# A change to a kernel

A Trainium2 kernel in raw Bass. Each change is traced through the code before it is run; then its result is given, and at the end why.

## The inputs

From the reference program:

~~~python
D_MODEL = 1024
BATCH = 1
SEQ = 512
DEPTH = 1
DEC_BATCH = 1
DEC_SEQ = 32
PAST_LEN = 512
CHUNK = 64
MIX_WIDTH = D_MODEL
WIDTH_A = MIX_WIDTH // 2
WIDTH_B = MIX_WIDTH - WIDTH_A
IN_COLS = 3 * WIDTH_A + 2 * WIDTH_B
CONV_A = 3
CONV_B = 31
N_KEYS = 128
N_EXPERTS = N_KEYS * N_KEYS
PEER_HEADS = 8
PEER_TOPK = 16
D_KEY = 128
PEER_BLOCK = 128
EPS = 1e-6
kernel_name = 'hymba_style_conv_hybrid_peer_stream_step'
_drawn_inputs = setup_inputs
def setup_inputs(seed: int = 0) -> dict:
    key = jax.random.key(seed)
    ks = jax.random.split(key, 20)
    f32 = jnp.float32
    def nrm(k, shape, scale):
        return jax.random.normal(k, shape, f32) * scale
    def gain(k, shape):
        return 1.0 + 0.05 * jax.random.normal(k, shape, f32)
    return {
        'x_prompt': nrm(ks[0], (BATCH, SEQ, D_MODEL), 1.0),
        'x_sample': nrm(ks[1], (DEC_BATCH, DEC_SEQ, D_MODEL), 1.0),
        'cache_conv_a': nrm(ks[2], (DEPTH, DEC_BATCH, CONV_A - 1, WIDTH_A), 1.0),
        'cache_conv_b': nrm(ks[3], (DEPTH, DEC_BATCH, CONV_B - 1, WIDTH_B), 1.0),
        'norm_mix_g': gain(ks[4], (DEPTH, D_MODEL)),
        'w_in': nrm(ks[5], (DEPTH, D_MODEL, IN_COLS), D_MODEL ** -0.5),
        'conv_a_w': nrm(ks[6], (DEPTH, CONV_A, WIDTH_A), CONV_A ** -0.5),
        'conv_b_w': nrm(ks[7], (DEPTH, CONV_B, WIDTH_B), CONV_B ** -0.5),
        'conv_b_b': nrm(ks[8], (DEPTH, WIDTH_B), 0.02),
        'conv_norm_g': gain(ks[9], (DEPTH, WIDTH_B)),
        'conv_norm_b': nrm(ks[10], (DEPTH, WIDTH_B), 0.02),
        'out_norm_a_g': gain(ks[11], (DEPTH, WIDTH_A)),
        'out_norm_b_g': gain(ks[12], (DEPTH, WIDTH_B)),
        'w_out': nrm(ks[13], (DEPTH, MIX_WIDTH, D_MODEL), MIX_WIDTH ** -0.5),
        'norm_ffn_g': gain(ks[14], (DEPTH, D_MODEL)),
        'w_q': nrm(ks[15], (DEPTH, D_MODEL, PEER_HEADS * 2 * D_KEY), D_MODEL ** -0.5),
        'sub_keys': nrm(ks[16], (DEPTH, PEER_HEADS, 2, N_KEYS, D_KEY), D_KEY ** -0.5),
        'u_experts': nrm(ks[17], (DEPTH, N_EXPERTS, D_MODEL), D_MODEL ** -0.5),
        'v_experts': nrm(ks[18], (DEPTH, N_EXPERTS, D_MODEL), PEER_HEADS ** -0.5),
        'final_norm_g': gain(ks[19], (D_MODEL,)),
    }
def setup_inputs(seed=0):
    import zlib
    import numpy as np
    out = dict(_drawn_inputs(seed))
    spreads = {}
    factors = {'conv_norm_b': 3.316}
    for name, (base, spread) in spreads.items():
        noise = np.random.default_rng([zlib.crc32(name.encode()), seed]).standard_normal(out[name].shape)
        drawn = base * np.exp(spread * noise) if base else spread * noise
        out[name] = __import__('jax').numpy.asarray(drawn.astype(out[name].dtype))
    for name, factor in factors.items():
        out[name] = (out[name] * factor).astype(out[name].dtype)
    return out
~~~

## The kernel

This version passes the check below. Parts that the changes do not touch are left out, as marked.

~~~python
from contextlib import ExitStack
import concourse.bass as bass
from concourse import mybir
F32 = mybir.dt.float32
F32R = mybir.dt.float32r
U32 = mybir.dt.uint32
I32 = mybir.dt.int32
F16 = mybir.dt.float16
ALU = mybir.AluOpType
ACT = mybir.ActivationFunctionType
AX_X = mybir.AxisListType.X
P = 128
D = 1024
KC = D // P
T_PROMPT, T_SAMPLE = 512, 32
T = T_PROMPT + T_SAMPLE
HALF = T // 2
WIDTH = 512
WC = WIDTH // P
TAPS_A, TAPS_B = 3, 31
HIST_A, HIST_B = TAPS_A - 1, TAPS_B - 1
PAD_A = 2 * HIST_A + T
PAD_B = 2 * HIST_B + T
HEADS, TOPK, NKEYS = 8, 16, 128
# ... lines 25 to 32 left out
RING = 4
N_IN, N_OUT, N_Q = 5 * WC, KC, 2 * HEADS
# ... lines 35 to 42 left out
FIRST_OUT = N_IN
FIRST_Q = FIRST_OUT + N_OUT
# ... lines 45 to 52 left out
PACKED = GATHERED - P
PACKED_AT = T - PACKED
PARTS = P // PACKED
# ... lines 56 to 58 left out
BATCH = 4
# ... lines 60 to 69 left out
DOTS_DENSE = (0, 8) + 6 * (11,)
DOTS_PACKED = 8
DOTS_A_GROUP = 5
DOTS_EARLY = sum(DOTS_FIRST) + sum(DOTS_DENSE) + DOTS_PACKED
DOTS_BEFORE = DOTS_EARLY + GTS * DOTS_A_GROUP
# ... lines 75 to 80 stand in the diff
def sums_until(v):
    return SLOTS * (min(max(v + 1, FIRST_SUM), LAST_SUM) - FIRST_SUM) // (LAST_SUM - FIRST_SUM)
FIRST_FETCH = FIRST_Q + 7
DOTS_AT = ((0, 0), (6, 0), (9, 4), (14, 14), (24, 22), (72, 88), (78, DOTS_EARLY),
           (N_Q + RING * U_BEFORE, DOTS_EARLY), (N_Q + RING * (U_BEFORE + GTS), DOTS_BEFORE), (N_Q + N_U - 2, SLOTS),
# ... lines 86 to 101 left out
CACHE_A = WC * 2 * HIST_A
N_CACHE = CACHE_A + WC * 2 * HIST_B
def build(nc, stream, x_t, params, sub_keys, u_rows, v_rows, final_g, y_dense, y_rows, caches):
    gates_dram = nc.dram_tensor("gates_dram", (GTS, P, NKEYS, GT), F32, kind="Internal").ap()
    acts_dram = nc.dram_tensor("acts_dram", (N_U // QUARTER, P, QUARTER * DENSE), F32, kind="Internal").ap()
    with ExitStack() as ctx:
        def sb_in(stack, name, shape, dt=F32):
            return stack.enter_context(nc.sbuf_tensor(name, shape, dt))
        def sb(name, shape, dt=F32):
            return sb_in(ctx, name, shape, dt)
        def sem(name):
            return ctx.enter_context(nc.semaphore(name))
# ... lines 114 to 116 left out
        mov_hi = sb_in(moving, "mov_hi", [P, KC, T], F32R)
        mov_lo = sb_in(moving, "mov_lo", [P, KC, T], F32R)
# ... lines 119 to 128 left out
        w_hi = sb("w_hi", [P, RING, KC * P], F32R)
        w_lo = sb("w_lo", [P, RING, KC * P], F32R)
        ones = sb("ones", [P, P])
        eps = sb("eps", [P, 1])
# ... lines 133 to 142 left out
        std = sb("std", [P, T])
        rstd = sb("rstd", [P, T])
        cache_out = sb("cache_out", [P, N_CACHE])
        mixer = ExitStack()
        proj = sb_in(mixer, "proj", [P, N_IN, T])
        pad_a = sb_in(mixer, "pad_a", [P, WC, PAD_A])
        pad_b = sb_in(mixer, "pad_b", [P, WC, PAD_B])
        conv = sb_in(mixer, "conv", [P, PAD_B])
        nrm = sb_in(mixer, "nrm", [P, KC, T])
        sq = sb_in(mixer, "sq", [P, KC, T])
# ... lines 153 to 179 left out
        first_copy = sb("first_copy", [P, 1])
# ... lines 181 to 211 left out
        ps_unit = ctx.enter_context(nc.psum_tensor("ps_unit", [P, 4, 512], F32))
# ... lines 213 to 217 left out
        hi_made = sem("hi_made")
        lo_made = sem("lo_made")
        low_made = sem("low_made")
        unit_done = sem("unit_done")
        act_took = sem("act_took")
# ... lines 223 to 226 left out
        sq_made = sem("sq_made")
        out_half_done = sem("out_half_done")
        late_out_done = sem("late_out_done")
        hid_made = sem("hid_made")
        sum_done = sem("sum_done")
# ... lines 232 to 237 stand in the diff
        mov_hi_made = sem("mov_hi_made")
        mov_lo_made = sem("mov_lo_made")
        low_odd_made = sem("low_odd_made")
        in_scaled = sem("in_scaled")
        sigmoid_made = sem("sigmoid_made")
        pool_step = sem("pool_step")
# ... lines 244 to 249 stand in the diff
        scaled_b = sem("scaled_b")
        silu_made = sem("silu_made")
        cache_made = sem("cache_made")
        cache_saved = sem("cache_saved")
# ... lines 254 to 297 left out
        def par_col(name, i, n=1):
            return par[:, PARAMS[name] + i:PARAMS[name] + i + n]
        def halves(ap):
            return ap.rearrange("p (a b) -> p a b", a=2)
        def half(ap, a):
            return ap[:, a * HALF:(a + 1) * HALF]
# ... lines 304 to 316 left out
        def wait_split(engine, lap, j, by_dve):
            if by_dve:
                engine.wait_ge(low_made, RING * (lap - LOW_LAP) + j + 1)
            else:
                engine.wait_ge(hi_made, RING * lap + j + 1)
                engine.wait_ge(lo_made, RING * lap + j + 1)
        def unit_psum(j):
            return ps_unit[:, 2 * (j % 2):2 * (j % 2) + 2, 0:HALF]
        def sum_psum(pair_of_banks):
            return ps_misc[:, 2 * pair_of_banks:2 * pair_of_banks + 2, 0:HALF]
        def tap_product(c, k):
            at = (k + TAPS_A * (c % 2)) * PAD_A
            return nrm[:].rearrange("p k t -> p (k t)")[:, at:at + HIST_A + T]
# ... lines 330 to 335 stand in the diff
                if not (isinstance(lap, int) and lap == 0):
                    wait_split(sp, lap - 1, j, by_dve)
                src = stream[bass.ds(RING * lap + j, 1)].rearrange("a p n -> p (a n)")
                sp.dma_start(raw[:, j, :], src).then_inc(raw_in[j], 16)
# ... lines 340 to 410 left out
        def _(pool):
            nc.gpsimd.memset(ones[:], 1.0).then_inc(consts_made, 1)
            nc.gpsimd.memset(eps[:], EPS).then_inc(consts_made, 1)
# ... lines 414 to 418 left out
            def split_low(lap, j):
                pool.wait_ge(raw_in[j], 16 * (lap + 1))
                pool.wait_ge(hi_made, RING * lap + j + 1)
                if not (isinstance(lap, int) and lap == 0):
                    pool.wait_ge(unit_done, RING * (lap - 1) + j + 1)
                nc.gpsimd.tensor_tensor(w_lo[:, j, :], raw[:, j, :], w_hi[:, j, :].bitcast(F32),
                                        ALU.subtract).then_inc(lo_made, 1)
            steps = [0]
            def step(ins):
                ins.then_inc(pool_step, 1)
                steps[0] += 1
                pool.wait_ge(pool_step, steps[0])
            def times(out, a, b):
                return nc.gpsimd.tensor_tensor(out, a, b, ALU.mult)
            def plus(out, a, b):
                return nc.gpsimd.tensor_tensor(out, a, b, ALU.add)
            rstd_2 = std[:]
            pool.wait_ge(lo_made, 1)
            split_low(0, 1)
            for u in range(N_IN):
                if u == 0:
# ... lines 440 to 452 stand in the diff
                    continue
                h, cc, b = (proj[:, 2 * WC + 3 * c + n] for n in range(3))
                if part == 1:
                    step(times(h, h, rstd_2))
                    pool.wait_ge(pads_ready, 1)
                    times(pad_a[:, c, HIST_A:HIST_A + T_PROMPT], h[:, 0:T_PROMPT], cc[:, 0:T_PROMPT])
# ... lines 459 to 464 stand in the diff
                    plus(taps[0], taps[0], taps[1]).then_inc(pool_step, 1)
                    steps[0] += 2
                    pool.wait_ge(pool_step, steps[0])
                    plus(h[:, 0:T_PROMPT], taps[0][:, 0:T_PROMPT], taps[2][:, 0:T_PROMPT])
                    step(plus(h[:, T_PROMPT:T], taps[0][:, HIST_A + T_PROMPT:], taps[2][:, HIST_A + T_PROMPT:]))
                    times(h, h, b).then_inc(ya_made, 1)
# ... lines 471 to 483 left out
            for u in range(N_IN + 1, FIRST_U):
# ... lines 485 to 487 left out
                if u == FIRST_Q + 2:
                    for a in range(2):
                        if a == 1:
                            split_low(u // RING, u % RING)
                        for k in range(1, KC, 2):
                            pool.wait_ge(mov_hi_made, (2 + a) * KC + k + 1)
# ... lines 494 to 499 left out
                if u == FIRST_OUT + RING:
                    for c in range(1, WC):
                        pool.wait_ge(sq_made, SQ_X + 2 * WC + c + 1)
                        ins = plus(sq[:, 0], sq[:, 0], sq[:, c])
                        if c < WC - 1:
                            step(ins)
                    ins.then_inc(silu_added, 1)
            for u in range(FIRST_U, RING * LOW_LAP):
                split_low(u // RING, u % RING)
                while fetched < fetched_by(u):
                    fetch(fetched)
                    fetched += 1
            for n in range(fetched, 2 * SLOTS):
# ... lines 513 to 530 stand in the diff
                        pe.wait_ge(sq_made, n_sq + k + 1)
                    for a in range(2):
                        last = nc.tensor.matmul(sum_psum(to)[:, a, :], ones[:], src(k)[:, a * HALF:(a + 1) * HALF],
                                                start=(k == 0), stop=(k == chunks - 1))
                    if k == chunks - 1:
                        last.then_inc(sum_done, 1)
            def total(squares, n, last_made, to, halves_of=(0, 1)):
                for src, last_one in ((squares[:, 0], False), (squares[:, KC - 1], True)):
# ... lines 539 to 545 left out
                last.then_inc(sum_done, 1)
            def first_units():
                def passes(j, w, m, k, first=False, last=False):
                    for a in range(2):
                        ins = nc.tensor.matmul(unit_psum(j)[:, a, :], w[:, j, k * P:(k + 1) * P], half(m[:, k], a),
                                               start=first, stop=last)
                    return ins
                pe.wait_ge(hi_made, 1)
                for k in range(KC):
                    pe.wait_ge(mov_hi_made, k + 1)
                    passes(0, w_hi, mov_hi, k, first=(k == 0))
                    if k > 0:
                        if k == 1:
                            pe.wait_ge(lo_made, 1)
                        passes(0, w_lo, mov_hi, k - 1)
                    pe.wait_ge(mov_lo_made, k + 1)
                    passes(0, w_hi, mov_lo, k)
                passes(0, w_lo, mov_hi, KC - 1, last=True).then_inc(unit_done, 1)
                pe.wait_ge(hi_made, 2)
                for k in range(KC):
                    passes(1, w_hi, mov_hi, k, first=(k == 0))
                    passes(1, w_hi, mov_lo, k)
                pe.wait_ge(lo_made, 2)
# ... lines 569 to 575 stand in the diff
            def square_sum(src, made, n, last_one):
                pe.wait_ge(made, n)
                for a in range(2):
                    ins = nc.tensor.matmul(sum_psum(0)[:, a, :], ones[:], half(src, a), start=not last_one, stop=last_one)
                if last_one:
                    ins.then_inc(sum_done, 1)
            pe.wait_ge(consts_made, 2)
            for n in range(WARM_UP):
                nc.tensor.matmul(unit_psum(0)[:, 0, 0:P], ones[:], ones[:], start=True, stop=True)
            first_units()
# ... lines 586 to 595 stand in the diff
                u = FIRST_OUT + group * WC + n
                pe.wait_ge(hi_made, u + 1)
                pe.wait_ge(lo_made, u + 1)
                for o in range(2):
                    q = KC * group + 2 * n + o
                    if q in (2, 3):
                        pe.wait_ge(std_made, 5 - q)
                    elif q > 3:
                        pe.wait_ge(dve_took, q - 3 if q < 6 else q - 1)
                    out = out_psum(q)
                    for k in range(WC):
                        if ready and o == 0:
                            pe.wait_ge(mov_hi_made, ready + k + 1)
                            pe.wait_ge(mov_lo_made, ready + k + 1)
                        for m, (w, mov) in enumerate(((w_hi, mov_hi), (w_hi, mov_lo), (w_lo, mov_hi))):
                            for a in range(2):
                                at = (WC * o + k) * P
                                last = nc.tensor.matmul(out[:, a, :], w[:, j, at:at + P],
# ... lines 614 to 633 stand in the diff
            pe.wait_ge(lo_made, FIRST_Q)
            for a in range(2):
                for o in range(2):
                    if a == 0:
                        pe.wait_ge(dve_took, OUTPUTS - 3 + o)
                    for k in range(WC):
                        for m, (w, mov) in enumerate(((w_hi, mov_hi), (w_hi, mov_lo), (w_lo, mov_hi))):
                            at = (WC * o + k) * P
                            last = nc.tensor.matmul(unit_psum(o)[:, a, :], w[:, RING - 1, at:at + P],
                                                    half(mov[:, WC + k], a),
                                                    start=(k == 0 and m == 0), stop=(k == WC - 1 and m == 2))
                    last.then_inc(unit_done if a and o else late_out_done, 1)
            total(sq, 2, (sq_made, SQ_H + KC), 0, (0,))
# ... lines 647 to 658 stand in the diff
                                    pe.wait_ge(low_odd_made, (a * KC + k) // 2 + 1)
# ... lines 660 to 670 stand in the diff
                    pe.wait_ge(scores_took, head)
                for side in range(2):
                    for t, at in enumerate(TILE_AT):
                        nc.tensor.matmul(ps_misc[:, t // 2, (t % 2) * 256 + side * P:(t % 2) * 256 + side * P + P],
                                         q_ring[:, 2 * s + side, at:at + P], keys[:, 2 * head + side, :],
                                         start=True, stop=True)
                    part, at = (head % PARTS) * PACKED, (head // PARTS) * 2 * NKEYS + side * NKEYS
                    last = nc.tensor.matmul(ps_misc[part:part + PACKED, 2, at:at + NKEYS],
# ... lines 679 to 684 stand in the diff
            for bank in (0, 2):
                for k in range(KC):
                    if bank == 2:
                        pe.wait_ge(packed_copied, 1)
                    tokens = nrm[:, k, DENSE:PACKED_AT] if bank == 0 else x_copies[:, k].rearrange("p g t -> p (g t)")
                    last = nc.tensor.transpose(ps_misc[:, bank + k // 4, (k % 4) * P:(k % 4 + 1) * P], tokens, ident[:])
                last.then_inc(rows_turned, 1)
            def q_unit(n):
                u = FIRST_Q + n
                pe.wait_ge(hi_made, u + 1)
                pe.wait_ge(lo_made, u + 1)
                for a in range(2):
                    if n == 2:
                        pe.wait_ge(act_took, N_IN + 1)
                    elif a == 0:
                        pe.wait_ge(q_half_took, n - 2)
                    else:
                        pe.wait_ge(act_took, N_IN + n)
# ... lines 703 to 707 left out
                    last.then_inc(unit_done if a else q_half_done, 1)
# ... lines 709 to 739 left out
            def turn(n):
                for t in range(DTILES):
                    src = (ij, gate_parts)[n // 2][:, n % 2, t].rearrange("p h k -> p (h k)")
# ... lines 743 to 787 left out
            def value_unit(lap, j, opening=False):
# ... lines 789 to 802 left out
                last.then_inc(unit_done, 1)
# ... lines 804 to 819 left out
        def _(act):
            def split_high(lap, j):
                lap, j = lap + j // RING, j % RING
                act.wait_ge(raw_in[j], 16 * (lap + 1))
                if not (isinstance(lap, int) and lap == 0):
                    act.wait_ge(unit_done, RING * (lap - 1) + j + 1)
                nc.scalar.activation(w_hi[:, j, :], raw[:, j, :], ACT.Copy).then_inc(hi_made, 1)
# ... lines 827 to 835 stand in the diff
            act.wait_ge(params_in, 16)
            for k in range(KC):
                if k == 1:
                    split_high(0, 0)
                act.wait_ge(x_in[k * XQ // KC], 16)
                nc.scalar.activation(mov_hi[:, k], hid[:, k], ACT.Copy,
                                     scale=par_col("mix_g", k)).then_inc(mov_hi_made, 1)
            nc.scalar.activation(sum_psum(1), halves(hid[:, 0]), ACT.Square).then_inc(sq_made, 1)
            split_high(0, 1)
            for k in range(1, KC):
                nc.scalar.activation(sq[:, k], hid[:, k], ACT.Square).then_inc(sq_made, 1)
# ... lines 847 to 850 left out
            def gates_of(c):
                act.wait_ge(in_scaled, 2 * c + 1)
                nc.scalar.activation(proj[:, 2 * c + 1], proj[:, 2 * c + 1], ACT.Sigmoid).then_inc(sigmoid_made, 1)
            def taps_of(c):
                act.wait_ge(pad_a_made, c + 1)
                for k in range(TAPS_A):
                    last = nc.scalar.activation(tap_product(c, k), pad_a[:, c, k:k + HIST_A + T], ACT.Copy,
                                                scale=par_col("conv_a_w", c * TAPS_A + k))
                last.then_inc(taps_made, 1)
            def squares_a(c):
                act.wait_ge(ya_made, c + 1)
                nc.scalar.activation(sq[:, WC + c], proj[:, 2 * WC + 3 * c], ACT.Square).then_inc(sq_made, 1)
            def group_high(c, src, gain):
                nc.scalar.activation(mov_hi[:, c], src, ACT.Copy, scale=gain).then_inc(mov_hi_made, 1)
            for u in range(N_IN):
                c, part = (u - 2 * WC) // 3, (u - 2 * WC) % 3
                if 0 < u < N_IN - 1:
# ... lines 868 to 896 stand in the diff
                act.wait_ge(scaled_b, c + 1)
                nc.scalar.activation(proj[:, 2 * c + 1], proj[:, 2 * c], ACT.Silu, bias=par_col("conv_norm_b", c),
                                     scale=par_col("conv_norm_g", c)).then_inc(silu_made, 1)
            split_high(first_out + 1, 0)
            for c in range(WC):
                act.wait_ge(silu_made, c + 1)
                nc.scalar.activation(sq[:, c], proj[:, 2 * c + 1], ACT.Square).then_inc(sq_made, 1)
# ... lines 904 to 906 left out
            act.wait_ge(rstd_made, 3)
# ... lines 908 to 910 left out
            for n in range(KC):
                if n in (2, 4):
                    split_high(FIRST_Q // RING, n // 2 - 1)
                if n < KC - 2:
                    act.wait_ge(dve_took, KC + n + 1)
                    nc.scalar.activation(sq[:, n], hid[:, n], ACT.Square).then_inc(sq_made, 1)
            for a in range(2):
                for n in (KC - 2, KC - 1):
                    act.wait_ge(hid_made, n - (KC - 2) + 2 * a + 1)
                    nc.scalar.activation(half(sq[:, n], a), half(hid[:, n], a), ACT.Square).then_inc(sq_made, 1)
            act.wait_ge(rstd_made, 4)
            for a in range(2):
                act.wait_ge(sum_done, 6 + a)
                nc.scalar.activation(half(std[:], a), sum_psum(0)[:, a, :], ACT.Sqrt, bias=eps[:],
                                     scale=1.0 / D).then_inc(std_made, 1)
# ... lines 926 to 998 left out
            def gate_group(tg):
                s = tg % 2
                for j in range(RING):
                    def between():
                        if j == 0 and tg > 1:
                            act.wait_ge(g_saved[s], 16 * (tg // 2))
                        take_gates(tg, s, 2 * j)
                        take_gates(tg, s, 2 * j + 1)
# ... lines 1007 to 1031 left out
            for v in range(N_V):
# ... lines 1033 to 1039 left out
                if v == LAST_SUM + 2:
                    act.wait_ge(row_sum_made, 1)
                    nc.scalar.activation(row_std[:, 0:1], row_sum[:, 0:1], ACT.Sqrt, bias=eps[:],
                                         scale=1.0 / D).then_inc(row_std_made, 1)
                if v == LAST_SUM + 7:
                    act.wait_ge(row_sum_made, 2)
                    nc.scalar.activation(row_std[0:PACKED, 1:2], row_sum[0:PACKED, 1:2], ACT.Sqrt, bias=eps[0:PACKED],
                                         scale=1.0 / D).then_inc(row_std_made, 1)
            for t in range(DTILES - 1):
# ... lines 1049 to 1052 left out
                nc.scalar.activation(tile_std[:, t:t + 1], tile_sum[:, t:t + 1], ACT.Sqrt, bias=eps[:],
                                     scale=1.0 / D).then_inc(tile_std_made, 1)
# ... lines 1055 to 1061 left out
            nc.scalar.activation(tile_std[:, t:t + 1], tile_sum[:, t + 1:t + 2], ACT.Sqrt, bias=last_bias[:],
                                 scale=1.0 / D).then_inc(tile_std_made, 1)
# ... lines 1064 to 1066 left out
        def _(dve):
            count = {"n": 0, "loop": 0}
            def step(ins):
                ins.then_inc(dve_step, 1)
                count["n"] += 1
            def settle():
                dve.wait_ge(dve_step, count["n"] + count["loop"])
# ... lines 1074 to 1077 left out
            def mov_low(n0, k, src, gain):
                dve.wait_ge(mov_hi_made, n0 + 1)
                nc.vector.scalar_tensor_tensor(out=mov_lo[:, k], in0=src, scalar=gain, in1=mov_hi[:, k].bitcast(F32),
                                               op0=ALU.mult, op1=ALU.subtract).then_inc(mov_lo_made, 1)
            def add_square(squares, k, n_sq=None):
                if n_sq:
                    dve.wait_ge(sq_made, n_sq)
                settle()
                ins = nc.vector.tensor_tensor(squares[:, 0], squares[:, 0], squares[:, k], ALU.add)
                if k == KC - 2:
# ... lines 1088 to 1096 stand in the diff
            nc.vector.tensor_copy(pad_a[:, :, HIST_A + T_PROMPT:2 * HIST_A + T_PROMPT],
                                  par_col("hist_a", 0, WC * HIST_A).rearrange("p (c n) -> p c n", c=WC))
            nc.vector.tensor_copy(pad_b[:, :, HIST_B + T_PROMPT:2 * HIST_B + T_PROMPT],
                                  par_col("hist_b", 0, WC * HIST_B).rearrange("p (c n) -> p c n", c=WC)
                                  ).then_inc(pads_ready, 1)
            for k in range(KC):
                dve.wait_ge(x_in[k * XQ // KC], 16)
                mov_low(k, k, hid[:, k], par_col("mix_g", k))
                if k == 0:
                    dve.wait_ge(raw_in[0], 16)
                    dve.wait_ge(hi_made, 1)
                    nc.vector.tensor_tensor(w_lo[:, 0, :], raw[:, 0, :], w_hi[:, 0, :].bitcast(F32),
                                            ALU.subtract).then_inc(lo_made, 1)
            for k in range(1, KC - 1):
                dve.wait_ge(sq_made, k + 1)
                settle()
                out = sum_psum(1) if k < KC - 2 else halves(sq[:, 0])
                ins = nc.vector.tensor_tensor(out, sum_psum(1), halves(sq[:, k]), ALU.add)
                if k < KC - 2:
                    step(ins)
            ins.then_inc(sq_added, 1)
            reciprocal(1, rstd[:])
            dve.wait_ge(pads_ready, 1)
            def conv_b(c):
# ... lines 1121 to 1132 left out
                for at, to, m in pieces:
                    x, w = tap(TAPS_B - 1, at, m)
                    last = nc.vector.scalar_tensor_tensor(out=proj[:, 2 * c, to:to + m], in0=x, scalar=w,
                                                          in1=tap_sums[0][:, at:at + m], op0=ALU.mult, op1=ALU.add)
                step(last)
                settle()
                for at, to, m in pieces:
                    last = nc.vector.tensor_tensor(proj[:, 2 * c, to:to + m], proj[:, 2 * c, to:to + m],
                                                   tap_sums[1][:, at:at + m], ALU.add)
# ... lines 1142 to 1166 stand in the diff
                if c < WC - 2:
# ... lines 1168 to 1180 stand in the diff
                if q % 2:
                    dve.wait_ge(unit_done, n + 1)
                else:
                    dve.wait_ge(out_half_done, q // 2 + 1)
                k = q % KC
                step(nc.vector.tensor_tensor(out_psum(q), out_psum(q), halves(factor), ALU.mult))
# ... lines 1187 to 1200 stand in the diff
            for q in range(KC - 2, KC):
                add_output(q, rstd_a)
            reciprocal(4, rstd_b)
            dve.wait_ge(rstd_made, 4)
            settle()
            for q in range(KC, OUTPUTS - 2):
                add_output(q, rstd_b)
# ... lines 1208 to 1211 left out
            for a in range(2):
                for o in range(2):
                    k = KC - 2 + o
                    if a and o:
                        dve.wait_ge(unit_done, FIRST_Q)
                    else:
                        dve.wait_ge(late_out_done, 2 * a + o + 1)
                    ins = nc.vector.tensor_tensor(half(part[o], a), unit_psum(o)[:, a, :], half(rstd_b, a), ALU.mult)
                    if a:
                        ins.then_inc(dve_took, 1)
# ... lines 1222 to 1225 left out
                    nc.vector.tensor_tensor(half(hid[:, k], a), half(hid[:, k], a), half(part[o], a),
                                            ALU.add).then_inc(hid_made, 1)
                dve.wait_ge(sq_made, SQ_H + KC - 1 + 2 * a)
                nc.vector.tensor_tensor(half(sq[:, 0], a), half(sq[:, 0], a), half(sq[:, KC - 2], a),
                                        ALU.add).then_inc(sq_added, 1)
# ... lines 1231 to 1253 left out
            def dot(n):
# ... lines 1255 to 1261 left out
                nc.vector.tensor_tensor_reduce(out=rows[:, n % ROWS_RING, :], in0=rows[:, n % ROWS_RING, :], in1=x_rows,
                                               scale=1.0, scalar=0.0, op0=ALU.mult, op1=ALU.add,
# ... lines 1264 to 1365 left out
            def dots_between(n):
                first = done[0]
# ... lines 1368 to 1398 left out
            def hot_batch(n):
# ... lines 1400 to 1403 left out
                def by_token(m):
                    at = by_slot(m, BATCH * n, BATCH * (n + 1)).rearrange("p (g x) -> p g x", x=2)
# ... lines 1406 to 1547 left out
    ins = [nc.dram_tensor(name, a.shape, mybir.dt.from_np(a.dtype), kind="ExternalInput").ap()
           for name, a in arrays.items()]
# ... lines 1550 to 1560 left out
~~~

## The check

Each version is built for the chip and then run in the instruction-level simulator with its race detector on. The run must end, and the outputs must be finite and agree with the reference within bounds. A version can fail by a data race, a semaphore race, a deadlock, NaN or inf, wrong values, a read of memory that it has not written, or a refusal by the build. The simulator fills memory that was never written with NaN and refuses most reads of bytes that still belong to an earlier tile.

## Change 1, to the kernel above

~~~diff
--- before.py
+++ after.py
@@ -75,6 +75,7 @@
 FIRST_SUM, LAST_SUM = 3, N_V - 8
 AHEAD = 3
 MADE_AHEAD = AHEAD + 1
+BUSY_FFN = 12
 WARM_UP = 12
 def value_slot(m):
     return (m + WHOLE) % SLOTS
@@ -232,6 +233,7 @@
         std_made = sem("std_made")
         sq_added = sem("sq_added")
         a_added = sem("a_added")
+        taps_added = sem("taps_added")
         silu_added = sem("silu_added")
         rstd_made = sem("rstd_made")
         nrm_made = sem("nrm_made")
@@ -244,6 +246,8 @@
         pad_a_made = sem("pad_a_made")
         taps_made = sem("taps_made")
         pads_ready = sem("pads_ready")
+        first_pad_made = sem("first_pad_made")
+        pad_b_made = sem("pad_b_made")
         conv_b_made = sem("conv_b_made")
         ya_made = sem("ya_made")
         centred = sem("centred")
@@ -330,6 +334,7 @@
         tap_sums = [ps_misc[:, 2 * n:2 * n + 2, :].rearrange("p b n -> p (b n)")[:, 0:HIST_B + T] for n in range(2)]
         def out_psum(q):
             return sum_psum(q - 2) if q in (2, 3) else unit_psum(q)
+        std_a = proj[:, N_IN - 2]
         @block.sync
         def _(sp):
             def load(lap, j, by_dve=False):
@@ -440,13 +445,23 @@
                     split_low(0, 2)
                     split_low(0, 3)
                     pool.wait_ge(rstd_made, 1)
+                    pool.wait_ge(first_pad_made, 1)
                 elif 1 < u < N_IN - 1:
                     split_low((u + 2) // RING, (u + 2) % RING)
                 if u == 2:
                     step(times(rstd_2, rstd[:], rstd[:]))
+                if u in (5, 7, 9):
+                    n = (u - 3) // 2
+                    pool.wait_ge(sigmoid_made, n + 1)
+                    pool.wait_ge(in_scaled, 2 * n)
+                    pool.wait_ge(pads_ready, 1)
+                    times(pad_b[:, n, HIST_B:HIST_B + T_PROMPT], proj[:, 2 * n, 0:T_PROMPT],
+                          proj[:, 2 * n + 1, 0:T_PROMPT])
+                    times(pad_b[:, n, 2 * HIST_B + T_PROMPT:PAD_B], proj[:, 2 * n, T_PROMPT:T],
+                          proj[:, 2 * n + 1, T_PROMPT:T]).then_inc(pad_b_made, 1)
                 c, part = (u - 2 * WC) // 3, (u - 2 * WC) % 3
                 pool.wait_ge(act_took, u + 1)
-                if u == 0:
+                if u < 2:
                     continue
                 if u < 2 * WC:
                     times(proj[:, u], proj[:, u], rstd[:]).then_inc(in_scaled, 1)
@@ -459,6 +474,11 @@
                     times(pad_a[:, c, 2 * HIST_A + T_PROMPT:PAD_A], h[:, T_PROMPT:T],
                           cc[:, T_PROMPT:T]).then_inc(pad_a_made, 1)
                 if part == 2:
+                    if c == WC - 1:
+                        step(times(b, b, rstd[:]))
+                        pool.wait_ge(taps_added, 1)
+                        times(h, h, b).then_inc(ya_made, 1)
+                        continue
                     times(b, b, rstd[:]).then_inc(pool_step, 1)
                     pool.wait_ge(taps_made, c + 1)
                     taps = [tap_product(c, k) for k in range(TAPS_A)]
@@ -513,18 +533,23 @@
                 fetch(n)
         @block.tensor
         def _(pe):
-            def unit(lap, j, hi, lo):
+            def unit(lap, j, hi, lo, between=None):
                 u = RING * lap + j
                 pe.wait_ge(hi_made, u + 1)
                 pe.wait_ge(lo_made, u + 1)
                 out = unit_psum(j)
                 for k in range(KC):
+                    if between and k == 2:
+                        between()
                     for n, (w, m) in enumerate(((w_hi, hi), (w_hi, lo), (w_lo, hi))):
                         for a in range(2):
                             last = nc.tensor.matmul(out[:, a, :], w[:, j, k * P:(k + 1) * P],
                                                     m[:, k, a * HALF:(a + 1) * HALF],
                                                     start=(k == 0 and n == 0), stop=(k == KC - 1 and n == 2))
                 last.then_inc(unit_done, 1)
+            def keep_busy(out, times):
+                for n in range(times):
+                    nc.tensor.matmul(out, ones[:], ones[:], start=True, stop=True)
             def channel_sum(src, ks, chunks, to, n_sq=None):
                 for k in ks:
                     if n_sq is not None:
@@ -569,7 +594,7 @@
                 for k in range(KC):
                     if k == 1:
                         square_sum(sq[:, KC - 1], sq_made, KC, False)
-                    if k == KC - 2:
+                    if k == 3:
                         square_sum(sq[:, 0], sq_added, 1, True)
                     ins = passes(1, w_lo, mov_hi, k, last=(k == KC - 1))
                 ins.then_inc(unit_done, 1)
@@ -586,10 +611,16 @@
             for j in range(2, RING):
                 pe.wait_ge(act_took, j - 1)
                 unit(0, j, mov_hi, mov_lo)
-            with pe.Fori(1, N_IN // RING) as lap:
+            with pe.Fori(1, N_IN // RING - 1) as lap:
                 for j in range(RING):
                     pe.wait_ge(act_took, RING * lap + j - 1)
                     unit(lap, j, mov_hi, mov_lo)
+            def sum_conv():
+                pe.wait_ge(conv_b_made, WC)
+                channel_sum(lambda c: proj[:, 2 * c], range(WC), WC, 0)
+            for j in range(RING):
+                pe.wait_ge(act_took, N_IN - RING + j - 1)
+                unit(N_IN // RING - 1, j, mov_hi, mov_lo, sum_conv if j == RING - 1 else None)
             def out_unit(group, n):
                 j = n % RING
                 ready = KC + group * WC if n == 0 else None
@@ -614,20 +645,35 @@
                                                         mov[:, WC * group + k, a * HALF:(a + 1) * HALF],
                                                         start=(k == 0 and m == 0), stop=(k == WC - 1 and m == 2))
                     last.then_inc(unit_done if o else out_half_done, 1)
-            pe.wait_ge(conv_b_made, WC)
-            channel_sum(lambda c: proj[:, 2 * c], range(WC), WC, 0)
+            def first_out(o, w, mov, k, first=False, last=False):
+                at = (WC * o + k) * P
+                for a in range(2):
+                    ins = nc.tensor.matmul(out_psum(o)[:, a, :], w[:, 0, at:at + P], half(mov[:, k], a),
+                                           start=first, stop=last)
+                return ins
             channel_sum(lambda c: sq[:, c], range(WC), WC, 1, SQ_X + WC - 1)
+            pe.wait_ge(act_took, N_IN)
+            pe.wait_ge(hi_made, FIRST_OUT + 1)
+            pe.wait_ge(lo_made, FIRST_OUT + 1)
+            for k in range(WC):
+                pe.wait_ge(mov_hi_made, KC + k + 1)
+                for o in range(2):
+                    first_out(o, w_hi, mov_hi, k, first=(k == 0))
+                    first_out(o, w_lo, mov_hi, k)
             pe.wait_ge(a_added, 1)
             pe.wait_ge(sq_made, SQ_X + 2 * WC)
             channel_sum(lambda n: sq[:, (WC, KC - 1)[n]], range(2), 2, 0)
-            pe.wait_ge(act_took, N_IN)
-            out_unit(0, 0)
+            for o in range(2):
+                for k in range(WC):
+                    pe.wait_ge(mov_lo_made, KC + k + 1)
+                    ins = first_out(o, w_hi, mov_lo, k, last=(k == WC - 1))
+                ins.then_inc(unit_done if o else out_half_done, 1)
             out_unit(0, 1)
             out_unit(0, 2)
+            out_unit(0, 3)
             pe.wait_ge(dve_took, WC)
             pe.wait_ge(silu_added, 1)
             channel_sum(lambda c: sq[:, c], (0,), 1, 1)
-            out_unit(0, 3)
             for n in range(WC - 1):
                 out_unit(1, n)
             pe.wait_ge(hi_made, FIRST_Q)
@@ -647,12 +693,14 @@
             total(sq, 3, (sq_made, SQ_H + KC + 2), 0, (1,))
             pe.wait_ge(dve_took, OUTPUTS)
             def first_queries():
-                for a in range(2):
-                    for j in range(2):
-                        if a == 0:
-                            pe.wait_ge(hi_made, FIRST_Q + j + 1)
-                            pe.wait_ge(lo_made, FIRST_Q + j + 1)
-                        for k in range(KC):
+                for j in range(2):
+                    pe.wait_ge(hi_made, FIRST_Q + j + 1)
+                    pe.wait_ge(lo_made, FIRST_Q + j + 1)
+                for a, lag in ((0, 0), (1, 3)):
+                    for k in range(KC + lag):
+                        for j, kj in ((0, k), (1, k - lag)):
+                            if not 0 <= kj < KC:
+                                continue
                             if j == 0:
                                 pe.wait_ge(mov_hi_made, (2 + a) * KC + k + 1)
                                 if k % 2:
@@ -660,11 +708,11 @@
                                 else:
                                     pe.wait_ge(mov_lo_made, 2 * KC + (a * KC + k) // 2 + 1)
                             for m, (w, mov) in enumerate(((w_hi, mov_hi), (w_hi, mov_lo), (w_lo, mov_hi))):
-                                last = nc.tensor.matmul(unit_psum(j)[:, a, :], w[:, j, k * P:(k + 1) * P],
-                                                        half(mov[:, k], a),
-                                                        start=(k == 0 and m == 0), stop=(k == KC - 1 and m == 2))
-                        if a == 1:
-                            last.then_inc(unit_done, 1)
+                                last = nc.tensor.matmul(unit_psum(j)[:, a, :], w[:, j, kj * P:(kj + 1) * P],
+                                                        half(mov[:, kj], a),
+                                                        start=(kj == 0 and m == 0), stop=(kj == KC - 1 and m == 2))
+                            if a == 1 and kj == KC - 1:
+                                last.then_inc(unit_done, 1)
             def head_scores(head, s):
                 pe.wait_ge(act_took, N_IN + 2 * head + 2)
                 if not (isinstance(head, int) and head == 0):
@@ -679,6 +727,7 @@
                                             q_ring[:, 2 * s + side, PACKED_AT:T], keys[:, 2 * head + side, :],
                                             start=True, stop=True)
                 last.then_inc(scores_done, 1)
+            keep_busy(ps_unit[:, 0, 0:P], BUSY_FFN)
             first_queries()
             pe.wait_ge(ident_made, 2)
             pe.wait_ge(nrm_made, 2 * KC)
@@ -827,9 +876,9 @@
             def take(lap, j, out, func=ACT.Copy):
                 act.wait_ge(unit_done, RING * lap + j + 1)
                 nc.scalar.activation(halves(out), unit_psum(j % RING), func).then_inc(act_took, 1)
-            def root(n, to, scale):
+            def root(n, to, scale, out=std):
                 act.wait_ge(sum_done, n)
-                nc.scalar.activation(halves(std[:]), sum_psum(to), ACT.Sqrt, bias=eps[:], scale=scale).then_inc(std_made, 1)
+                nc.scalar.activation(halves(out[:]), sum_psum(to), ACT.Sqrt, bias=eps[:], scale=scale).then_inc(std_made, 1)
             act.dma_start(par[:], params).then_inc(params_in, 16)
             act.wait_ge(consts_made, 2)
             nc.scalar.activation(first_copy[:], eps[:], ACT.Sqrt)
@@ -868,29 +917,31 @@
                     split_high(0, u + 3)
                 if u > 2 * WC and part == 2:
                     taps_of(c)
+                if u == N_IN - 1:
+                    for n in range(WC):
+                        act.wait_ge(centred, n + 1)
+                        nc.scalar.activation(sq[:, n], proj[:, 2 * n], ACT.Square).then_inc(sq_made, 1)
                 if u > 0:
                     take(0, u, proj[:, u])
                 if u == 1:
                     gates_of(0)
                 if 4 <= u <= 2 * WC and u % 2 == 0:
                     gates_of(u // 2 - 1)
+                if u == 2 * WC:
+                    nc.scalar.activation(first_copy[:], eps[:], ACT.Sqrt)
                 if u > 2 * WC and part == 1 and c > 0:
                     squares_a(c - 1)
             first_out = FIRST_OUT // RING
             act.wait_ge(act_took, N_IN)
             for c in range(WC - 1):
                 group_high(c, proj[:, 2 * WC + 3 * c], par_col("out_a_g", c))
-            for c in range(WC):
-                act.wait_ge(centred, c + 1)
-                nc.scalar.activation(sq[:, c], proj[:, 2 * c], ACT.Square).then_inc(sq_made, 1)
+            root(3, 1, 1.0 / WIDTH)
             act.wait_ge(ya_made, WC)
             group_high(WC - 1, proj[:, 2 * WC + 3 * (WC - 1)], par_col("out_a_g", WC - 1))
             squares_a(WC - 1)
-            root(3, 1, 1.0 / WIDTH)
+            root(4, 0, 1.0 / WIDTH, out=std_a)
             split_high(first_out, 2)
             split_high(first_out, 3)
-            act.wait_ge(rstd_made, 2)
-            root(4, 0, 1.0 / WIDTH)
             act.wait_ge(cache_made, 1)
             act.dma_start(caches, cache_out[:]).then_inc(cache_saved, 16)
             for c in range(WC):
@@ -1088,9 +1139,9 @@
                     ins.then_inc(sq_added, 1)
                 else:
                     step(ins)
-            def reciprocal(n, out):
+            def reciprocal(n, out, src=std):
                 dve.wait_ge(std_made, n)
-                nc.vector.reciprocal(out, std[:]).then_inc(rstd_made, 1)
+                nc.vector.reciprocal(out, src[:]).then_inc(rstd_made, 1)
             dve.wait_ge(params_in, 16)
             nc.vector.memset(pad_a[:, :, 0:HIST_A], 0.0)
             nc.vector.memset(pad_b[:, :, 0:HIST_B], 0.0)
@@ -1142,25 +1193,21 @@
                 last.then_inc(conv_b_made, 1)
             for c in range(WC):
                 if c == 0:
-                    dve.wait_ge(act_took, 1)
+                    dve.wait_ge(act_took, 2)
                     dve.wait_ge(rstd_made, 1)
+                    nc.vector.tensor_tensor(proj[:, 1], proj[:, 1], rstd[:], ALU.mult).then_inc(in_scaled, 1)
                     step(nc.vector.tensor_tensor(proj[:, 0], proj[:, 0], rstd[:], ALU.mult))
                     settle()
+                    dve.wait_ge(sigmoid_made, 1)
+                    nc.vector.tensor_tensor(pad_b[:, c, 2 * HIST_B + T_PROMPT:PAD_B], proj[:, 0, T_PROMPT:T],
+                                            proj[:, 1, T_PROMPT:T], ALU.mult)
+                    nc.vector.tensor_tensor(pad_b[:, c, HIST_B:HIST_B + T_PROMPT], proj[:, 0, 0:T_PROMPT],
+                                            proj[:, 1, 0:T_PROMPT], ALU.mult).then_inc(first_pad_made, 1)
+                    dve.wait_ge(first_pad_made, 1)
                 else:
-                    dve.wait_ge(in_scaled, 2 * c)
-                dve.wait_ge(sigmoid_made, c + 1)
-                nc.vector.tensor_tensor(pad_b[:, c, HIST_B:HIST_B + T_PROMPT], proj[:, 2 * c, 0:T_PROMPT],
-                                        proj[:, 2 * c + 1, 0:T_PROMPT], ALU.mult)
-                step(nc.vector.tensor_tensor(pad_b[:, c, 2 * HIST_B + T_PROMPT:PAD_B], proj[:, 2 * c, T_PROMPT:T],
-                                             proj[:, 2 * c + 1, T_PROMPT:T], ALU.mult))
-                settle()
+                    dve.wait_ge(pad_b_made, c)
+                    dve.wait_ge(conv_b_made, c)
                 conv_b(c)
-            for c in range(WC - 1):
-                mov_low(KC + c, c, proj[:, 2 * WC + 3 * c], par_col("out_a_g", c))
-            dve.wait_ge(sum_done, 2)
-            for c in range(WC):
-                nc.vector.scalar_tensor_tensor(out=halves(proj[:, 2 * c]), in0=sum_psum(0), scalar=-1.0 / WIDTH,
-                                               in1=halves(proj[:, 2 * c]), op0=ALU.mult, op1=ALU.add).then_inc(centred, 1)
             for c in range(1, WC - 1):
                 dve.wait_ge(sq_made, SQ_X + c + 1)
                 ins = nc.vector.tensor_tensor(sq[:, WC], sq[:, WC], sq[:, WC + c], ALU.add)
@@ -1168,13 +1215,23 @@
                     step(ins)
                     settle()
             ins.then_inc(a_added, 1)
+            dve.wait_ge(sum_done, 2)
+            for c in range(WC):
+                nc.vector.scalar_tensor_tensor(out=halves(proj[:, 2 * c]), in0=sum_psum(0), scalar=-1.0 / WIDTH,
+                                               in1=halves(proj[:, 2 * c]), op0=ALU.mult, op1=ALU.add).then_inc(centred, 1)
+            dve.wait_ge(taps_made, WC)
+            taps, h = [tap_product(WC - 1, k) for k in range(TAPS_A)], proj[:, 2 * WC + 3 * (WC - 1)]
+            step(nc.vector.tensor_tensor(taps[0], taps[0], taps[1], ALU.add))
+            settle()
+            dve.wait_ge(pad_a_made, WC)
+            nc.vector.tensor_tensor(h[:, T_PROMPT:T], taps[0][:, HIST_A + T_PROMPT:], taps[2][:, HIST_A + T_PROMPT:],
+                                    ALU.add)
+            nc.vector.tensor_tensor(h[:, 0:T_PROMPT], taps[0][:, 0:T_PROMPT], taps[2][:, 0:T_PROMPT],
+                                    ALU.add).then_inc(taps_added, 1)
+            for c in range(WC - 1):
+                mov_low(KC + c, c, proj[:, 2 * WC + 3 * c], par_col("out_a_g", c))
+            reciprocal(2, rstd[:])
             mov_low(KC + WC - 1, WC - 1, proj[:, 2 * WC + 3 * (WC - 1)], par_col("out_a_g", WC - 1))
-            dve.wait_ge(pad_a_made, WC)
-            for pad, hist, at in ((pad_a, HIST_A, 0), (pad_b, HIST_B, CACHE_A)):
-                out = cache_out[:, at:at + WC * 2 * hist].rearrange("p (c s n) -> p c s n", c=WC, s=2)
-                nc.vector.tensor_copy(out[:, :, 0, :], pad[:, :, T_PROMPT:T_PROMPT + hist])
-                last = nc.vector.tensor_copy(out[:, :, 1, :], pad[:, :, 2 * hist + T - hist:2 * hist + T])
-            last.then_inc(cache_made, 1)
             rstd_a, rstd_b, part = proj[:, 2 * WC + 1], proj[:, 2 * WC + 2], (proj[:, 2 * WC + 4], proj[:, 2 * WC + 5])
             def add_output(q, factor):
                 n = FIRST_OUT + q // 2
@@ -1187,14 +1244,20 @@
                 settle()
                 dve.wait_ge(dve_took, q)
                 nc.vector.tensor_tensor(halves(hid[:, k]), halves(hid[:, k]), out_psum(q), ALU.add).then_inc(dve_took, 1)
-            reciprocal(2, rstd[:])
-            dve.wait_ge(rstd_made, 2)
+            reciprocal(3, rstd_a, std_a)
+            dve.wait_ge(rstd_made, 3)
+            for q in range(2):
+                add_output(q, rstd_a)
             dve.wait_ge(centred, WC)
             for c in range(WC):
                 nc.vector.tensor_tensor(proj[:, 2 * c], proj[:, 2 * c], rstd[:], ALU.mult).then_inc(scaled_b, 1)
-            reciprocal(3, rstd_a)
-            dve.wait_ge(rstd_made, 3)
-            for q in range(KC - 2):
+            dve.wait_ge(pad_a_made, WC)
+            for pad, hist, at in ((pad_a, HIST_A, 0), (pad_b, HIST_B, CACHE_A)):
+                out = cache_out[:, at:at + WC * 2 * hist].rearrange("p (c s n) -> p c s n", c=WC, s=2)
+                nc.vector.tensor_copy(out[:, :, 0, :], pad[:, :, T_PROMPT:T_PROMPT + hist])
+                last = nc.vector.tensor_copy(out[:, :, 1, :], pad[:, :, 2 * hist + T - hist:2 * hist + T])
+            last.then_inc(cache_made, 1)
+            for q in range(2, KC - 2):
                 add_output(q, rstd_a)
             for c in range(WC):
                 mov_low(KC + WC + c, WC + c, proj[:, 2 * c + 1], par_col("out_b_g", c))
~~~

### Trace

**Step 1. The hunks in order.**
- Constant `BUSY_FFN`; new semaphores `taps_added`, `first_pad_made`, `pad_b_made`; `std_a = proj[:, N_IN - 2]` (slot 18).
- Pool: waits `first_pad_made` at u = 0, makes `pad_b` for n = 1..3 at u = 5, 7, 9, skips scaling at u = 1, and has a short path for c = 3 at u = 19.
- PE: `unit` gains `between`; the square sum moves to k = 3; `sum_conv` goes inside unit 19; `first_out` splits output unit 0; `out_unit(0, 3)` moves earlier; `first_queries` is reordered; `keep_busy` writes `ps_unit` bank 0.
- ACT: `root` gains `out`; centred squares move to u = 19; a dummy Sqrt comes at u = 8; `root(3)` moves ahead of the `ya_made` wait; `root(4)` writes `std_a`.
- DVE: scales proj 1 and makes the first `pad_b`; adds the c = 3 taps; centring, `mov_low`, reciprocals, caches and the first two outputs change place.

**Step 2. Can two engines confuse `in_scaled`?** DVE makes increment 1 (proj 1) and Pool makes 2..7 (u = 2..7). `gates_of(0)` waits for 1. Pool cannot increment before `pool.wait_ge(first_pad_made, 1)`. DVE raises that only after `sigmoid_made` 1, which comes after the wait for `in_scaled` 1 was met. The increments are therefore ordered and proj[2n] corresponds to count 2n.

**Step 3. Does the early Pool wait deadlock?** `first_pad_made` needs `act_took` 2, hence unit 1, whose `lo_made` 2 comes from `split_low(0, 1)` before the Pool loop. `square_sum(sq[:, 0])` at k = 3 waits for `sq_added`, made by ACT and DVE without any PE result. The first square sum at k = 1 still carries `start`. No cycle results.

**Step 4. `pad_b`, first, middle and last trips.** At u = 5, n = 1, `sigmoid_made` 2 comes from ACT at u = 4 after `in_scaled` 3 (Pool u = 3). At u = 7, `sigmoid_made` 3 comes from ACT u = 6 after `in_scaled` 5. At u = 9, `sigmoid_made` 4 comes from ACT u = 8 after `in_scaled` 7 (Pool u = 7). Unit 8 needs `lo_made` 9, which Pool made at u = 6. DVE's `conv_b(c)` overwrites proj[2c] only after `pad_b_made` c, so Pool's reads are over.

**Step 5. `sum_conv` inside unit 19.** It waits for `conv_b_made` 4, so DVE has finished with `tap_sums` in `ps_misc`; it writes banks 0 and 1, while unit 19 uses `ps_unit` banks 2 and 3. The accumulation groups are in different banks. `sum_done` 2 releases centring, then ACT squares at u = 19, then `take(0, 19)`. PE does not wait for those squares inside the unit. DVE's preceding `a_added` loop needs `squares_a(2)`, issued by ACT at u = 18. Square counts keep their order: 8, three of group A, four centred, then the last A. This chain runs.

**Step 6. `std` and `std_a`.** Pool uses `std` as `rstd_2` through u = 18. ACT's `root(3, 1, ...)` overwrites `std`. Before that, `taps_of(3)` waited for `pad_a_made` 4, and Pool makes that after `step(times(h, h, rstd_2))` at u = 18. Slot 18, read by the same Pool step's `pad_a` products, is free too. Both are ordered.

**Step 7. Who still reads `rstd` when it is replaced?** Pool at u = 19 runs `step(times(b, b, rstd[:]))` after `act_took` 20. DVE runs `reciprocal(2, rstd[:])`, which writes the same `[P, T]` bytes. Is the read ordered before the write?

The write waits for `std_made` 2. ACT's `root(3, 1, 1.0 / WIDTH)` gives it, after the `act_took` wait, three `group_high` calls and `sum_done` 3. Formerly `act.wait_ge(ya_made, WC)` stood above that root; now it stands below.

PE gives `sum_done` 3 after unit 19 and the four centred squares. Unit 19 needs `lo_made` 20, made by Pool at u = 17. The `lo_made` 21 wait follows the sum, and Pool makes it at u = 18 anyway. Nothing on this path contains Pool's u = 19 product.

On DVE itself, before the reciprocal, the waits are `taps_made` 4 (ACT), `pad_a_made` 4 (Pool at u = 18) and `mov_hi_made` KC + 1 to KC + 3 (ACT, groups 0..2). `taps_added` runs from DVE to Pool, the wrong direction. The wait that would cover Pool's read is `mov_hi_made` KC + 4, reached after `ya_made` 4, but it belongs to `mov_low(KC + WC - 1, ...)`, which comes after the reciprocal.

So Pool's read of `rstd` and DVE's write have no ordering edge. The Trainium skill's architecture page says that engines run independently and synchronise only through semaphores. If the write lands first, `b` of the last group is multiplied by the wrong normaliser. Pool's likely earlier start is timing, not an order.

**Step 8. Later output units.** `first_out` waits for `act_took` 20 before `unit_psum(0)` and `(1)`. Its delayed `w_hi` by `mov_lo` passes need `mov_lo_made` KC + 4, which DVE makes before it waits for output 0, so no loop arises. For q = 2, `std_made` 3 covers `root(4)` reading `sum_psum(0)`; for q = 3, `std_made` 2 covers `sum_psum(1)`. `out_unit(0, 3)` at q = 6 waits for `dve_took` 5, covering q = 4 in the same banks. The silu sum then waits for `dve_took` 4, covering q = 3.

**Step 9. DVE taps and caches.** DVE overwrites h for c = 3 after `pad_a_made` 4, so Pool's last reads of the old h are complete. Pool multiplies only after `taps_added`. The cache copies precede ACT's `cache_made` wait without needing later ACT work. These close.

**Step 10. Queries and busy work.** In `first_queries`, half 1 runs kj = k - 3 for j = 1 through k = 10; j = 0 finishes at k = 7, so the `unit_done` increments keep the order 0, 1. Each accumulation group starts at kj = 0 and stops at kj = 7. `keep_busy` writes bank 0 after `dve_took` reached `OUTPUTS`, and the next query group restarts it. PE order suffices there.

**Step 11. Weighing.** One fault was found: the missing order between Pool's last `rstd` product and DVE's second reciprocal, present on every schedule as a missing edge, even where the data would come out right. The lines of the two accesses and of the waits named in step 7 are printed. The forecast is that the race detector reports a read on Pool against a write on DVE at `rstd`, before any value comparison.

Verdict before the run: it fails with a data race (chance of passing: 8 in 100).

### Result

The version failed with a data race.

~~~text
RaceCondition: Single-core race (core 0)
WRITE(rstd) without proper synchronization with prior op READ(rstd) which is Pool instruction #71, but this WRITE is only synchronized with Pool instructions through #70.
Prior Instruction I-971 :  PL TensorTensor wait:S[act_took]>=20 out=[dt.float32@proj_set+10336:[[10880, 128], [1, 544]]] in=[dt.float32@proj_set+10336:[[10880, 128], [1, 544]], dt.float32@rstd_set:[[544, 128], [1, 544]]] op=AluOpType.mult  update:S[pool_step]++1
Current Instruction I-9006 : DVE Reciprocal wait:S[std_made]>=2 out=[dt.float32@rstd_set:[[544, 128], [1, 544]]] in=[dt.float32@std_set:[[544, 128], [1, 544]]]  update:S[rstd_made]++1
~~~

## Trying a fix

Step 7 found this fault. Pool instruction #71, I-971, is its `step(times(b, b, rstd[:]))` after `act_took` 20; the write, I-9006, is DVE's `reciprocal(2, rstd[:])` behind `std_made` 2, synchronised with Pool only through #70. The repair puts `mov_hi_made` KC + 4, which follows `ya_made` 4, before that write.

~~~diff
--- before.py
+++ after.py
@@ -1231,6 +1231,6 @@
             for c in range(WC - 1):
                 mov_low(KC + c, c, proj[:, 2 * WC + 3 * c], par_col("out_a_g", c))
+            mov_low(KC + WC - 1, WC - 1, proj[:, 2 * WC + 3 * (WC - 1)], par_col("out_a_g", WC - 1))
             reciprocal(2, rstd[:])
-            mov_low(KC + WC - 1, WC - 1, proj[:, 2 * WC + 3 * (WC - 1)], par_col("out_a_g", WC - 1))
             rstd_a, rstd_b, part = proj[:, 2 * WC + 1], proj[:, 2 * WC + 2], (proj[:, 2 * WC + 4], proj[:, 2 * WC + 5])
             def add_output(q, factor):
~~~

Pool waits for its `rstd` product before the product that raises `ya_made` 4. ACT waits for that count before `group_high(WC - 1, ...)`, and DVE now waits for ACT's increment before the reciprocal. ACT needs only `std_made` 2's sources and `taps_added` there, never `rstd_made` 2, so no cycle forms. All semaphore counts and the order of the reciprocals stay. A second race among the many moved instructions, or in left-out lines, is the remaining risk. Chance of passing: 80 in 100.

The patched version passed the check.

The run confirms that `reciprocal(2, rstd[:])` after the last `mov_low` removes the reported race, and that no further fault shows in the check; the patched version was not run on a chip. The patch cures the fault. It is not the only repair: a wait on DVE for `ya_made` `WC` directly before the reciprocal would order the same pair, though that version was not run. It gives up the overlap of that reciprocal with Pool's last group-A work, but ACT's early `root(3, 1, 1.0 / WIDTH)` stays. The change's other hunks were not tested alone.

## Why change 1 failed

The rule comes from the checker's message: a write must be synchronised with every earlier read of the same bytes by another engine. Before the change two things each protected `rstd`: `act.wait_ge(ya_made, WC)` stood above the root that gives `std_made` 2, and the reciprocal stood after the last `mov_low`.

A chip would be exposed too: the Trainium skill's architecture page calls unsynchronised access a real hazard. Whether the write would in fact overtake the read was not run.

The trace in hindsight. Step 7 decided it: it found the exact pair, traced both sides and saw that `ya_made` 4 had dropped below the root. It also named the wait that would cover the read, which is the one the patch uses.

Step 5 counts squares although `SQ_X` is not printed, and step 4 speaks of `conv_b`, whose first lines are left out. The patched version's pass settles, for the checker only, the doubts on deadlock, `pad_b`, `std_a` and the query order closed in steps 2 to 6 and 8 to 10.

To carry over. When a change moves a producer above a wait on another engine, or moves a write above a wait on its own engine, list every buffer that the moved write or the consumers downstream overwrite, and check that each one's last reader on the waited engine is still covered by some remaining semaphore.
